# A change to a kernel

A Trainium2 kernel in Tile. Each change is traced through the code before it is run; then its result is given, and at the end why.

## The inputs

From the reference program:

~~~python
D_MODEL = 1024
BATCH = 1
SEQ = 512
DEPTH = 1
DEC_BATCH = 8
DEC_SEQ = 8
PAST_LEN = 4096
PAGE_SIZE = 128
N_HEADS = 8
HEAD_DIM = 64
N_KV = 2
HPG = N_HEADS // N_KV
D_ATT = N_HEADS * HEAD_DIM
KV_W = N_KV * HEAD_DIM
CMP_BLOCK = 32
CMP_STRIDE = 16
CMP_HIDDEN = 128
SLC_BLOCK = 64
N_SEL = 16
WINDOW = 512
Q_CHUNK = 32
S5_GROUP = 16
S5_STATE = 64
D_SSM = 512
N_SSM_GROUPS = D_SSM // S5_GROUP
N_BUCKETS = 32
MAX_DISTANCE = 128
ALPHA = (2 * DEPTH) ** 0.25
BETA = (8 * DEPTH) ** -0.25
LN_EPS = 1e-5
IN_WIDTHS = (D_ATT, KV_W, KV_W, KV_W, KV_W, KV_W, KV_W, 3 * N_HEADS, D_ATT, D_SSM, D_SSM, 2 * D_MODEL)
D_IN = sum(IN_WIDTHS)
kernel_name = 'nsa_s5_parallel_deepnorm_step'
~~~

The reference program's inputs, by name, type and shape:

~~~text
x_prompt: float32 [1, 512, 1024]
x_sample: float32 [8, 8, 1024]
cache_kv_cmp: float32 [1, 320, 128, 2, 2, 64]
cache_kv_slc: float32 [1, 320, 128, 2, 2, 64]
state_win_kv: float32 [1, 8, 512, 2, 2, 64]
state_ssm_re: float32 [1, 8, 32, 64]
state_ssm_im: float32 [1, 8, 32, 64]
page_table: int32 [8, 32]
rel_bias: float32 [32, 8]
w_in: float32 [1, 1024, 4888]
cmp_w1: float32 [1, 2, 32, 64, 128]
cmp_b1: float32 [1, 2, 128]
cmp_w2: float32 [1, 2, 128, 64]
cmp_b2: float32 [1, 2, 64]
cmp_pos: float32 [1, 2, 32, 64]
ssm_a_re: float32 [1, 32, 64]
ssm_a_im: float32 [1, 32, 64]
ssm_log_dt: float32 [1, 32]
ssm_b_re: float32 [1, 32, 64, 16]
ssm_b_im: float32 [1, 32, 64, 16]
ssm_c_re: float32 [1, 32, 16, 64]
ssm_c_im: float32 [1, 32, 16, 64]
ssm_d: float32 [1, 32, 16]
ssm_glu_w: float32 [1, 2, 512, 512]
ssm_glu_b: float32 [1, 2, 512]
w_att_out: float32 [1, 512, 1024]
w_ssm_out: float32 [1, 512, 1024]
w_o: float32 [1, 1024, 1024]
ln_g: float32 [1, 1024]
ln_b: float32 [1, 1024]
~~~

## The kernel

This version passes the check below. Parts that the changes do not touch are left out, as marked.

~~~python
import math
from contextlib import ExitStack
import numpy as np
import concourse.bass as bass
import concourse.tile as tile
from concourse import mybir
F = mybir.dt.float32
FR = mybir.dt.float32r
I32 = mybir.dt.int32
AF = mybir.ActivationFunctionType
OP = mybir.AluOpType
AX = mybir.AxisListType
PSUM = bass.MemoryType.PSUM
DRAM = bass.MemoryType.DRAM
DM = 1024
SEQ = 512
NB = 8
NT = 8
TOK = SEQ + NB * NT
NH = 8
HD = 64
ALPHA = 2.0 ** 0.25
NEG = -1e30
LZ = 640
NCB = 255
ZST = 3
EARLY = 2
OFF_Q, OFF_KV, OFF_ZA, OFF_U, OFF_ZS, OFF_GM = 0, 512, 1304, 1816, 2328, 2840
def _buckets(dist):
    n = np.maximum(dist, 0)
    nf = np.maximum(n, 1).astype(np.float32)
    large = 16 + (np.log(nf / np.float32(16)) / np.float32(math.log(8.0)) * np.float32(16)).astype(np.int32)
    return np.where(n < 16, n, np.minimum(large, 31))
# ... lines 34 to 38 left out
    def put(where, name, a):
        a = np.asarray(a, np.float32).reshape(a.shape[0], -1)
        full = np.zeros((128, a.shape[1]), np.float32)
        full[:a.shape[0]] = a
        start = sum(c.shape[1] for c in where)
        where.append(full)
        at[name] = (start, start + a.shape[1])
# ... lines 46 to 70 left out
def rr(ap, pat, **kw):
    return ap.rearrange(pat, **kw)
class Hybrid:
    def __init__(self, ctx, tc, A, O, stop=None, dbg=None):
        self.ctx, self.tc, self.nc, self.A, self.O = ctx, tc, tc.nc, A, O
        self.dbg = dbg or {}
        self.stop = stop
    def pool(self, name, bufs=1, side=None, space=None, ctx=None):
        kw = {}
        if space is not None:
            kw["space"] = space
        else:
            kw["side"] = side
        if space is not DRAM:
            kw["reuse_waits"] = "tile"
        return (ctx or self.ctx).enter_context(self.tc.tile_pool(name=name, bufs=bufs, **kw))
    def act(self, out, in_, func=AF.Copy, **kw):
        return self.nc.scalar.activation(out, in_, func, **kw)
    def after(self, ins, *others):
        for o in others:
            self.tc.add_manual_dep(ins.ins, o.ins.name, mybir.DependencyInfo(mybir.DependencyClass.Sync, mybir.DependencyReason.DATA))
    def split(self, hi, lo, src, scale=None, lo_eng=None):
        nc = self.nc
        eng = lo_eng or nc.vector
        if scale is None:
            self.act(hi, src)
            eng.tensor_tensor(lo, src, hi.bitcast(F), op=OP.subtract)
        else:
            self.act(hi, src, scale=scale)
            eng.scalar_tensor_tensor(lo, src, scale, hi.bitcast(F), op0=OP.mult, op1=OP.subtract)
    def mm3(self, out, lh, rh, start, stop, **kw):
        (lhi, llo), (rhi, rlo) = lh, rh
        mm = self.nc.tensor.matmul
        mm(out, lhi, rhi, start=start, stop=False, **kw)
        mm(out, lhi, rlo, start=False, stop=False, **kw)
        mm(out, llo, rhi, start=False, stop=stop, **kw)
    def tr(self, out, in_):
        k = in_.shape[0]
        return self.nc.tensor.transpose(out, in_, self.ident[:k, :k])
    def psum(self, tag, shape, name=None):
        return self.ps.tile(shape, F, name=name or ("p_" + tag), tag=tag, bufs=self.psbufs[tag])
    def bank(self):
        self.turn += 1
        return self.psum(self.banks[self.turn % len(self.banks)], [128, 512])
    def tap(self, name, ap):
        if name in self.dbg:
            self.nc.sync.dma_start(self.dbg[name], ap)
# ... lines 118 to 160 left out
    def constants(self):
        nc, A, cp = self.nc, self.A, self.cp
        self.c1 = cp.tile([128, _CST.shape[1]], F, name="cst")
        nc.sync.dma_start(self.c1[:], A["cst"])
        def c(name, k=128):
            a, b = _AT[name]
            return self.c1[:k, a:b]
        self.ident, self.ob, self.hm, self.cmod, self.i16 = c("ident"), c("ob"), c("hm"), c("cmod"), c("i16")
        self.c4 = c("c4")
    def tables(self):
        nc, A, cp = self.nc, self.A, self.cp
        tp = self.p0
        c2 = tp.tile([128, _CST2.shape[1]], F, name="cst2")
        nc.sync.dma_start(c2[:], A["cst2"])
        def c(name, k=128):
            a, b = _AT[name]
            return c2[:k, a:b]
        rel = tp.tile([33, 8], F, name="relx")
        nc.sync.dma_start(rel[0:32, :], A["rel_bias"])
        nc.vector.memset(rel[32:33, :], 1.0)
        v = tp.tile([8, LZ], F, name="vtab")
# ... lines 182 to 185 left out
        self.vD = self.dr.tile([8, LZ], F, name="vD")
        nc.gpsimd.dma_start(self.vD[:], v[:])
        vd = self.vD[:]
        btr = tp.tile([128, 136], F, name="btr")
# ... lines 190 to 192 left out
        bts = cp.tile([128, 136], F, name="bts")
# ... lines 194 to 196 left out
        self.bc = cp.tile([128, NCB], F, name="bc")
        nc.vector.tensor_copy(self.bc[:, 0:247], self.rel31.to_broadcast([128, 247]))
        nc.vector.tensor_copy(self.bc[:, 247:255], rr(bts[:, 0:128], "p (n s) -> p n s", s=16)[:, :, 15])
        self.bw = cp.tile([128, 4, 128], F, name="bw")
# ... lines 201 to 203 left out
        self.bl = cp.tile([128, 16, 8], F, name="bl")
        nc.vector.tensor_copy(self.bl[:], rr(bts[:, 0:128], "p (c s) -> p s c", s=16))
        self.bn = cp.tile([128, 4, 64], F, name="bn")
# ... lines 207 to 211 left out
        pt = tp.tile([32, 8], I32, name="pt")
        with nc.allow_non_contiguous_dma("page table"):
            nc.sync.dma_start(pt[:], rr(A["page_table"], "b p -> p b"))
        ptf = tp.tile([32, 8], F, name="ptf")
# ... lines 216 to 219 left out
        fi = tp.tile([128, 2, 8], F, name="fi")
        nc.vector.tensor_scalar(fi[:], pi[:], 8.0, self.cmod, op0=OP.mult, op1=OP.add)
        self.idx = cp.tile([128, 2, 8], I32, name="idx")
        nc.vector.tensor_copy(self.idx[:], fi[:])
        self.idx2 = cp.tile([128, 2, 2, 8], I32, name="idx2")
        for h in range(2):
            nc.vector.tensor_scalar(self.idx2[:, h], fi[:], 2.0, float(h), op0=OP.mult, op1=OP.add)
        px = tp.tile([32, 8, 8], F, name="ptx")
# ... lines 228 to 231 left out
        self.idx4 = cp.tile([128, 8, 8], I32, name="idx4")
# ... lines 233 to 235 left out
    def load_x(self):
        nc, A, pa = self.nc, self.A, self.pa
        self.xTh = pa.tile([128, 8, TOK], FR, name="xTh")
        self.xTl = pa.tile([128, 8, TOK], FR, name="xTl")
        self.xTs = pa.tile([128, 8, 64], F, name="xTs")
        z = self.p0.tile([128, 128], F, name="zero")
        nc.vector.memset(z[:], 0.0)
        pz = self.psum("ca", [128, 128])
        def warm(n, *behind):
            for _ in range(n):
                mm = nc.tensor.matmul(pz[:], z[:], z[:], start=True, stop=True)
                self.after(mm, *behind)
        warm(10)
        for i in range(5):
            m = 128 if i < 4 else 64
            src = rr(A["x_prompt"], "o (i p) c -> (o i) p c", p=128)[i] if i < 4 else rr(A["x_sample"], "b t c -> (b t) c")
            x = self.p0.tile([128, DM], F, name="xp", tag="xp", bufs=5)
# ... lines 253 to 268 left out
    def w_raw(self, pieces, cut=1):
        w = self.pc.tile([128, 8, 264], F, name="wraw", tag="raw", bufs=2)
        at = 0
        for c, m in pieces:
            for k in range(cut):
                ks = slice(8 // cut * k, 8 // cut * (k + 1))
                self.wdma = self.nc.sync.dma_start(w[:, ks, at:at + m], rr(self.A["w_in"], "(k p) c -> p k c", p=128)[:, ks, c:c + m])
            at += m
        return w
    def w_split(self, w, n, paired=False, cut=1, eng=None):
        self.wn += 1
        hi, lo = ((self.pa, self.pc)[self.wn % 2].tile([128, 8, 264], FR, name=nm, tag=nm, bufs=1) for nm in ("whi", "wlo"))
# ... lines 281 to 309 left out
    def inproj_u(self):
        nc, pa = self.nc, self.pa
        self.uD = self.dr.tile([TOK, 512], F, name="uD")
        for j in range(2):
            raw = self.wu if j == 0 else self.w_raw([(OFF_U + 256, 256)])
            hi, lo = self.w_split(raw, 256, cut=2 - j)
            def put(i, p):
                n = 256 if i < 4 else 128
                st = pa.tile([128, TOK], F, name="ust", tag="zst", bufs=ZST)
                self.act(st[:, 0:n], p[:, :n])
                dst = self.uD[i * 128:min(i * 128 + 128, TOK), j * 256:(j + 1) * 256]
                nc.gpsimd.dma_start(dst if i < 4 else rr(dst, "t (h c) -> h t c", h=2), st[:, 0:n])
            self.natural(raw, hi, lo, 256, put)
    def inproj_kv(self):
        nc, A, O, cp, pa = self.nc, self.A, self.O, self.cp, self.pa
        kvc = [pa.tile([128, TOK], F, name="kvc", tag="zst", bufs=ZST) for _ in range(2)]
        self.kvn = self.pk.tile([128, 4, 536], F, name="kvn")
        self.kvs = cp.tile([64, 792], F, name="kvs")
        self.kvD = self.dr.tile([SEQ, 256], F, name="kvD")
# ... lines 329 to 331 left out
            def put(i, p):
                if i == 4:
                    for h in range(2):
                        self.act(self.kvs[:, 264 * j + 132 * h:264 * j + 132 * (h + 1)], p[h * 64:(h + 1) * 64, :132])
                elif j:
                    self.act(self.kvn[:, i, 264 * j - 256:264 * j + 8], p[:, :264])
                else:
                    self.act(kvc[i // 2][:, i % 2 * 256:i % 2 * 256 + 256], p[:, :256])
                    self.act(self.kvn[:, i, 0:8], p[:, 256:264])
# ... lines 341 to 345 left out
        self.gp = cp.tile([128, 4, 24], F, name="gp")
        self.gs = cp.tile([64, 24], F, name="gs")
# ... lines 348 to 350 left out
    def kv_out(self):
        nc, A, O = self.nc, self.A, self.O
        for a in range(2):
            nc.scalar.dma_start(rr(O[3 + a], "d o (i p) k g e -> p (d o i) (k g e)", p=128), self.kvn[:, :, a * 256:(a + 1) * 256])
            nc.scalar.dma_start(rr(O[7 + a], "d b t k g e -> (d b t) (k g e)"), self.kvs[:, a * 256:(a + 1) * 256])
        win = rr(O[9], "d b w k g e -> (d b) w (k g e)")
        for b in range(NB):
            nc.scalar.dma_start(win[b, 504:512, :], self.kvs[b * 8:(b + 1) * 8, 512:768])
    def proj(self, hi, lo, u, put):
        for hf in range(2):
            p = self.bank()
            s = slice(hf * 288, hf * 288 + 288)
            c = slice(u * 128, (u + 1) * 128)
            for k in range(8):
                self.mm3(p[:, :288], (hi[:, k, c], lo[:, k, c]), (self.xTh[:, k, s], self.xTl[:, k, s]), k == 0, k == 7)
            put(s, p[:, :288])
    def inproj_q(self):
        nc, cp, pa = self.nc, self.cp, self.pa
        self.qs = self.pk.tile([128, 2, 4, SEQ], FR, name="qs")
        self.grp = [slice(g * 64, (g + 1) * 64) for g in range(2)]
        self.qb = cp.tile([128, 4, 128], F, name="qb")
# ... lines 372 to 376 left out
                def put(s, p):
                    n = min(s.stop, SEQ) - s.start
                    t = slice(s.start, s.start + n)
                    for g in range(2):
                        a, b = self.grp[g], self.grp[1 - g]
                        self.act(self.qs[a, g, r, t], p[a, :n], scale=0.125)
                        nc.vector.scalar_tensor_tensor(self.qs[b, g, r, t], p[a, :n], 0.125, self.qs[a, g, r, t].bitcast(F),
                                                       op0=OP.mult, op1=OP.subtract)
                        if s.stop > SEQ:
                            c0 = g * 32 + r * 8
                            self.act(rr(self.qb[a], "p w (b c) -> p w b c", b=2)[:, :, :, c0:c0 + 8],
                                     rr(p[a, n:], "p (w b t) -> p w b t", w=4, b=2), scale=0.125)
                self.proj(hi, lo, u, put)
    def inproj_rest(self, first, last):
        nc, pa = self.nc, self.pa
        if not first:
            self.zD = self.dr.tile([8, 128, TOK], F, name="zD")
            self.gD = self.dr.tile([16, 128, TOK], F, name="gD")
        win = rr(self.O[9], "d b w k g e -> (d b) (w k g e)")
        old = rr(self.A["state_win_kv"], "b w k g e -> b (w k g e)")
        for j2 in range(first, last):
# ... lines 398 to 406 left out
            for u in range(2):
                j = 2 * j2 + u
                st = pa.tile([128, TOK], F, name="zst", tag="zst", bufs=ZST)
                def put(s, p):
                    self.act(st[:, s], p, AF.Tanh, scale=0.5)
                    if j < 8:
                        nc.vector.scalar_tensor_tensor(st[:, s], st[:, s], 1.0, p, op0=OP.add, op1=OP.mult)
                self.proj(hi, lo, u, put)
                (nc.sync if j < 8 else nc.gpsimd).dma_start(self.zD[j] if j < 8 else self.gD[j - 8], st[:])
    def s5(self):
        nc, A, O, p5 = self.nc, self.A, self.O, self.p5
        V, G = nc.vector, nc.gpsimd
        TT, TS, ST = V.tensor_tensor, V.tensor_scalar, V.scalar_tensor_tensor
        def t5(shape, name, tag=None, bufs=1):
            return p5.tile(shape, F, name=name, tag=tag or name, bufs=bufs)
# ... lines 422 to 444 left out
        self.kD = self.dr.tile([32, 16, 240], F, name="kD")
# ... lines 446 to 453 left out
        mg, ph, k, x, x2, sv, cv, t0, t1, t2 = (t[:] for t in w)
        magic = 1.5 * 2.0 ** 23
        ki_ = p5.tile([128, 32], I32, name="ki_")
# ... lines 457 to 486 left out
        TT(sv, sv, x, op=OP.mult)
        TT(sv, sv, x, op=OP.add)
# ... lines 489 to 498 left out
        TT(x, sv, sq, op=OP.mult)
# ... lines 500 to 502 left out
        TT(sv, sv, cq, op=OP.mult)
        TT(sv, sv, t2, op=OP.add)
# ... lines 505 to 527 left out
        def cmul(o, a, b, n):
            so, sa = slice(8 - o - n + 1, 9 - o), slice(8 - a - n + 1, 9 - a)
            br = pr[:, 8 - b:9 - b, :].to_broadcast([128, n, 32])
            bi = pi[:, 8 - b:9 - b, :].to_broadcast([128, n, 32])
            TT(tt[:, :n, :], pi[:, sa, :], bi, op=OP.mult)
            TT(pr[:, so, :], pr[:, sa, :], br, op=OP.mult)
            TT(pr[:, so, :], pr[:, so, :], tt[:, :n, :], op=OP.subtract)
            TT(tt[:, :n, :], pi[:, sa, :], br, op=OP.mult)
            TT(pi[:, so, :], pr[:, sa, :], bi, op=OP.mult)
            TT(pi[:, so, :], pi[:, so, :], tt[:, :n, :], op=OP.add)
# ... lines 538 to 540 left out
        def bc(t):
            return rr(t, "p (g o) -> p g o", o=1).to_broadcast([128, 32, 16])
# ... lines 543 to 559 left out
        def powers(dst, x, y, g0, m0, mn, step=1):
            tmp = t5([128, 8, 9, 16], "wb", "wb")
            def f(t):
                return rr(t[:, g0:g0 + 8, :], "p g (o c) -> p g o c", o=1).to_broadcast([128, 8, mn, 16])
            def q(t):
                v = t[:]
                return bass.AP(tensor=v.tensor, offset=v.offset + m0 * 32 + g0, ap=[v.ap[0], [1, 8], [32 * step, mn], [0, 16]])
            TT(tmp[:, :, :mn, :], f(y), q(pi), op=OP.mult)
            TT(dst, f(x), q(pr), op=OP.mult)
            TT(dst, dst, tmp[:, :, :mn, :], op=OP.add)
        U = t5([128, 32, 96], "U")
        X = t5([128, 73, 2, 16], "X")
# ... lines 572 to 607 left out
        self.yD = self.dr.tile([32, 128, 72], F, name="yD")
        kd = self.kD[:]
        def kern(b):
# ... lines 611 to 624 left out
            T = t5([128, 8, 128], "T", "wa", 2)
# ... lines 626 to 628 left out
            return ca, T
        def read(b, ca, T):
            g0 = b * 8
            Hg = t5([128, 8, 72], "Hg", "Hg", 1)
# ... lines 633 to 678 left out
        def swap(t):
            return bass.AP(tensor=t.tensor, offset=t.offset + 16, ap=list(t.ap)[:-2] + [[-16, 2], [1, 16]])
        def turn(dst, src, k, t, n):
            m = [rr(ak[:, j, k], "p (o r) g -> p o r g", o=1).to_broadcast([128, n, 2, 16]) for j in range(2)]
            G.tensor_tensor(t[:, 0, :n], m[0], src, op=OP.mult)
            G.tensor_tensor(t[:, 1, :n], m[1], swap(src), op=OP.mult)
            G.tensor_tensor(dst, dst, t[:, 0, :n], op=OP.add)
            G.tensor_tensor(dst, dst, t[:, 1, :n], op=OP.add)
# ... lines 687 to 702 left out
        hs = t5([128, 8, 2, 16], "hs")
        p = self.psum("S", [128, 2, 128])
        for j in range(2):
            self.tr(p[:, j, :], sn[:, j, :])
        V.tensor_copy(rr(hs[:], "p b r g -> p r b g"), rr(p[:], "p r (b g) -> p r b g", b=8))
        Z, Z2 = t5([128, 2, 8, 16], "Z", "s1", 2), t5([128, 2, 8, 16], "Z2", "s1", 2)
        for ri in range(2):
            m = [rr(ak[:, j, 0, ri], "p (o g) -> p o g", o=1).to_broadcast([128, 8, 16]) for j in range(2)]
            TT(Z[:, ri], hs[:, :, ri], m[0], op=OP.mult)
            TT(Z2[:, ri], hs[:, :, 1 - ri], m[1], op=OP.mult)
        TT(Z[:], Z[:], Z2[:], op=OP.add)
        TT(Z[:], Z[:], rr(X[:, 64:72], "p b r g -> p r b g"), op=OP.add)
# ... lines 715 to 721 left out
        for b in range(4):
            read(b, *kt[b])
            if b < 2:
                kt.append(kern(b + 2))
        pf = self.psum("S", [16, 2, 128])
        for ri in range(2):
# ... lines 728 to 732 left out
    def silu2(self, kv, h, n, pool, bufs=1):
        nc = self.nc
        hs = pool.tile([128, 2, n], F, name="hs", tag="hs", bufs=bufs)
        th = pool.tile([128, 2, n], F, name="hth", tag="hth", bufs=1)
        self.act(hs[:], h, AF.Identity, bias=self.hb[:, kv:kv + 1])
        self.act(th[:], hs[:], AF.Tanh, scale=0.5)
        nc.vector.scalar_tensor_tensor(hs[:], th[:], 1.0, hs[:], op0=OP.add, op1=OP.mult)
        return hs
    def cmp_weights(self):
        nc, A, cp = self.nc, self.A, self.cp
        self.hb = cp.tile([128, 2], F, name="hb")
        self.w2 = cp.tile([128, 2, 64], F, name="w2")
        self.kb2 = cp.tile([128, 1], F, name="kb2")
        self.vb2 = cp.tile([128, 128], F, name="vb2")
        self.b1 = cp.tile([128, 2], F, name="b1c")
        self.pos = cp.tile([128, 2, 2, 8], F, name="pos")
        nc.sync.dma_start(self.w2[:], rr(A["cmp_w2"], "k h d -> h k d"))
        for g in range(2):
            nc.sync.dma_start(self.kb2[g * 64:(g + 1) * 64], rr(A["cmp_b2"][0:1], "o d -> d o"))
            b2 = A["cmp_b2"]
            nc.sync.dma_start(self.vb2[:, g * 64:(g + 1) * 64],
                              bass.AP(tensor=b2.tensor, offset=b2.offset + 64, ap=[[0, 128], [1, 64]]))
        with nc.allow_non_contiguous_dma("small vectors"):
            nc.sync.dma_start(self.b1[:], rr(A["cmp_b1"], "k h -> h k"))
        for kv in range(2):
            pn, pt = (self.p5.tile([128, 8, 32], F, name=nm, tag="s1", bufs=2) for nm in ("pn", "pt"))
# ... lines 759 to 764 left out
    def load_w1(self, dst, kv, f):
        src = rr(self.A["cmp_w1"][kv], "(f a p) (e d) h -> f a d (p e) h", f=2, a=4, e=2)
        for a in range(4):
            self.nc.sync.dma_start(dst[a * 32:(a + 1) * 32], src[f, a])
    def blocks(self, out, in_):
        self.nc.vector.transpose(out=out, in_=in_)
    def prompt(self):
        nc, A, cp, pp = self.nc, self.A, self.cp, self.pp
        V = nc.vector
        self.banks = "mm", "mm", "ca"
        bt = pp.tile([128, 8, 512], F, name="bt")
        vd = self.vD[:]
        nc.gpsimd.dma_start(bt[:], bass.AP(tensor=vd.tensor, offset=vd.offset + 1, ap=[[1, 128], [LZ, 8], [1, 512]]))
        KT = pp.tile([128, 2, 2, 512], FR, name="kth"), pp.tile([128, 2, 2, 512], FR, name="ktl")
# ... lines 779 to 786 left out
        for kv in range(2):
            ch = pp.tile([128, 4, 2, 64], F, name="ch", tag="pt", bufs=4)
# ... lines 789 to 791 left out
            xt = pp.tile([128, 8, 66], F, name="xt", tag="xt", bufs=2)
            for g in range(2):
                self.blocks(xt[:, :, g * 32:(g + 1) * 32], ch[:, :, g])
            V.tensor_copy(xt[:, :, 64:66], rr(self.pos[:, kv], "p f r -> p r f"))
            xts.append(xt)
        kczs = pp.tile([128, 2, 2, 32], FR, name="kczs")
        vcp = pp.tile([32, 128], F, name="vcp")
        nc.gpsimd.memset(vcp[:], 0.0)
        self.aD = self.dr.tile([128, 4, SEQ], F, name="aD")
        def first(kv):
            w = pp.tile([128, 16, 128], F, name="w1", tag="b8", bufs=3)
            for f in range(2):
                self.load_w1(w[:, 8 * f:8 * f + 8], kv, f)
            return w
# ... lines 806 to 814 left out
    def prompt_compress(self, kv, w1, xt, kczs, vcp):
        nc, pp = self.nc, self.pp
        V = nc.vector
# ... lines 818 to 822 left out
        ph = rr(ph[:, 0:64], "p (g n) -> p g n", g=2)[:, :, 0:31]
        sl = self.silu2(kv, ph, 31, pp)
        p2 = self.psum("S", [128, 128])
        if kv:
            for g in range(2):
                nc.tensor.matmul(p2[0:31, g * 64:(g + 1) * 64], sl[:, g, :], self.w2[:, 1, :], start=True, stop=True)
            V.scalar_tensor_tensor(vcp[0:31, :], p2[0:31, :], 0.5, self.vb2[0:31, :], op0=OP.mult, op1=OP.add)
            return
        kcz = pp.tile([128, 32], F, name="kcz", tag="bcp")
        nc.gpsimd.memset(kcz[:], 0.0)
        nc.gpsimd.memset(kczs[:, :, 1].bitcast(F), 0.0)
        for g in range(2):
            nc.tensor.matmul(p2[g * 64:(g + 1) * 64, 0:31], self.w2[:, 0, :], sl[:, g, :], start=True, stop=True)
        self.act(kcz[:, 0:31], p2[:, 0:31], AF.Identity, bias=self.kb2[:], scale=0.5)
        for g in range(2):
            a, b = self.grp[g], self.grp[1 - g]
# ... lines 839 to 841 left out
    def split_keys(self, hi, lo, src):
        for g in range(2):
            a, b = self.grp[g], self.grp[1 - g]
            self.act(hi[a, g], src[a])
            self.act(hi[b, g], src[a])
            self.nc.vector.tensor_tensor(lo[a, g], src[a], hi[a, g].bitcast(F), op=OP.subtract)
    def prompt_scores(self, out, g, r, q, hi, lo):
        mm, t = self.nc.tensor.matmul, slice(q, q + 128)
        mm(out, self.qs[:, g, r, t], hi, start=True, stop=False)
        mm(out, self.qs[:, g, r, t], lo, start=False, stop=True)
    def prompt_tile(self, i, KT, kczs, vcp, bt):
        nc, pp = self.nc, self.pp
        V = nc.vector
        def small(name, n=8):
            return pp.tile([128, n], F, name=name, tag=name, bufs=2)
# ... lines 857 to 861 left out
        for br in range(2):
            P4s = []
            for g in range(2):
                P4 = pp.tile([128, 4, 512], F, name="P4", tag="b8", bufs=3)
                P4s.append(P4)
                mx, sm = (small(nm)[:, 0:4] for nm in ("amx", "asm"))
                for r in range(4):
                    p = self.psum("S", [128, 512])
                    self.prompt_scores(p[:, :n], g, r, q0, KT[0][:, br, g, :n], KT[1][:, br, g, :n])
                    back = bass.AP(tensor=bv.tensor, offset=bv.offset + 512 * (g * 4 + r) + n - 1, ap=[bv.ap[0], [-1, n]])
                    V.tensor_tensor_reduce(out=P4[:, r, :n], in0=p[:, :n], in1=back, scale=1.0,
                                           scalar=NEG, op0=OP.add, op1=OP.max, accum_out=mx[:, r:r + 1])
                V.tensor_scalar(mx[:], mx[:], -1.0, None, op0=OP.mult)
                for r in range(4):
                    self.act(P4[:, r, :n], P4[:, r, :n], AF.Exp, bias=mx[:, r:r + 1], accum_out=sm[:, r:r + 1])
                V.reciprocal(sm[:], sm[:])
                V.tensor_tensor(sm[:], sm[:], rr(self.gp[:, i], "p (h k) -> p h k", k=3)[:, g * 4:g * 4 + 4, 1 + br], op=OP.mult)
                for r in range(4):
                    if r < 1:
                        self.act(P4[:, r, :n], P4[:, r, :n], scale=sm[:, r:r + 1])
                    else:
                        V.tensor_scalar(P4[:, r, :n], P4[:, r, :n], sm[:, r:r + 1], None, op0=OP.mult)
            for kt in range(i + 1):
                PTs = []
                for g in range(2):
# ... lines 887 to 889 left out
                    PT = pp.tile([128, 512], F, name="pt", tag="pt", bufs=4)
                    done = self.act(PT[:], pt[:])
                    PTs.append(PT)
                c0 = 256 * br + 128
                for g in range(2):
                    mm = nc.tensor.matmul(acc[gr[g]], self.kvn[:, kt, c0 + g * 64:c0 + (g + 1) * 64], PTs[g][:], start=br == 0 and kt == 0,
                                          stop=False, skip_group_check=True)
                    if g == 0:
                        self.after(mm, done)
            yield
        nb = min(31, 7 + 8 * i)
        bcp = pp.tile([128, 4, 2, 32], F, name="bcp", tag="bcp")
# ... lines 902 to 905 left out
        for r in range(4):
            for g in range(2):
                nc.tensor.matmul(p[:, r, g], self.qs[:, g, r, q0:q0 + 128], rr(kczs[:, g], "p k n -> p (k n)"), start=True, stop=True)
        pc = pp.tile([128, 8, 32], F, name="pc", tag="pc", bufs=1)
        pv = rr(p[:], "p r g n -> p (r g) n")
        V.tensor_tensor(pc[:], pv[:, :, 32:64], rr(bcp[:], "p r g n -> p (r g) n"), op=OP.add)
        V.tensor_tensor(pc[:], pc[:], pv[:, :, 0:32], op=OP.add)
        mx, sm = small("amx"), small("asm")
        V.tensor_reduce(mx[:], pc[:], axis=AX.X, op=OP.max)
        V.tensor_scalar(mx[:], mx[:], -1e28, None, op0=OP.max)
        def b32(t):
            return rr(t, "p (h o) -> p h o", o=1).to_broadcast([128, 8, 32])
# ... lines 918 to 927 left out
        for g in range(2):
# ... lines 929 to 931 left out
            pcTs.append(pp.tile([32, 512], F, name="pcT", tag="pt", bufs=4))
            done = self.act(pcTs[g][:], rr(pt[:], "n r q -> n (r q)"))
        for g in range(2):
            mm = nc.tensor.matmul(acc[gr[g]], vcp[:, gr[g]], pcTs[g][:], start=False, stop=True, skip_group_check=True)
            if g == 0:
                self.after(mm, done)
        st = pp.tile([128, 4, 128], F, name="ast", tag="ast", bufs=1)
# ... lines 939 to 941 left out
    def gather(self, out, cache, idx):
        src = rr(self.A[cache], "n (k s) v g d -> (n k) (s v g d)", s=out.shape[1])
        self.nc.gpsimd.indirect_dma_start(
            out=rr(out, "c s v g d -> c (s v g d)"), out_offset=None, in_=src,
            in_offset=bass.IndirectOffsetOnAxis(ap=idx, axis=0))
    def compress_setup(self):
        nc, A, pw = self.nc, self.A, self.pw
        self.w1s = [[pw.tile([128, 16, 128], FR, name=f"w1{nm}{kv}") for nm in ("h", "l")] for kv in range(2)]
        for kv, (hi, lo) in enumerate(self.w1s):
            raw = pw.tile([128, 16, 128], F, name="w1r", tag="xt", bufs=2)
# ... lines 952 to 956 left out
        for i in range(2):
            e = [pw.tile([128, 2, 2, 130], FR, name=f"ev{nm}{i}") for nm in ("h", "l")]
            for t in e:
                nc.gpsimd.memset(t[:].bitcast(F), 0.0)
            self.evs.append(e)
        for _ in self.compress_half(1, NB):
            pass
    def compress_gather(self, u):
        b, q = divmod(u, 4)
        G = self.pc.tile([128, 2, 4, 2, 2, 64], F, name="gc", tag="raw", bufs=2)
        for t in range(2):
            self.gather(G[:, t], "cache_kv_cmp", self.idx4[:, 2 * q + t, b:b + 1])
        return G
    def compress_rows(self, h):
        return [(self.pw if h else self.pc).tile([128, 8, 2, 128], F, name="xt", tag="xt" if h else nm, bufs=h + 1) for nm in ("whi", "wlo")]
    def compress_blocks(self, xs, u, G):
        for t in range(2):
            at = (2 * (u % 2) + t) * 32
            for kv in range(2):
                for g in range(2):
                    self.blocks(xs[kv][:, :, g, at:at + 32], G[:, t, :, kv, g])
                    yield
    def compress_half(self, j, ahead):
        xs = self.compress_rows(j % 2)
        self.xs.append(xs)
        for u in (2 * j, 2 * j + 1):
            yield from self.compress_blocks(xs, u, self.G.pop(0))
            if u + 2 < 4 * ahead:
                self.G.append(self.compress_gather(u + 2))
    def first_layer(self, kv, h, x, acc):
        for k2 in range(4):
            self.evn += 1
            xt = self.evs[self.evn % 2]
            self.split(xt[0][:, :, :, 1:129], xt[1][:, :, :, 1:129], x[:, 2 * k2:2 * k2 + 2])
            for r in range(2):
                for f in range(2):
                    wj = 8 * f + 2 * k2 + r
                    to, at, n = (126, 0, 130) if h and f else (128 * h, 1 + f, 128)
                    self.mm3(acc[:, :, to:to + n], (self.w1s[kv][0][:, wj, :], self.w1s[kv][1][:, wj, :]),
                             (xt[0][:, r, :, at:at + n], xt[1][:, r, :, at:at + n]),
                             h == 0 and wj == 0, h == 1 and wj == 15, skip_group_check=True)
            yield
    def second_layer(self, kv, sl, p2, out):
        nc, V = self.nc, self.nc.vector
        p2 = p2[:, kv]
        if kv == 0:
            for g in range(2):
                nc.tensor.matmul(rr(p2[g * 64:(g + 1) * 64], "p t d -> p (t d)")[:, 0:255], self.w2[:, 0, :], sl[:, g, :],
                                 start=True, stop=True)
            V.memset(out[:, 255:256], 0.0)
            self.act(out[:, 0:255], rr(p2, "p t d -> p (t d)")[:, 0:255], AF.Identity, bias=self.kb2[:], scale=0.5)
        else:
            for t in range(2):
                m = 128 - t
                for g in range(2):
                    nc.tensor.matmul(p2[:m, t, g * 64:(g + 1) * 64], sl[:, g, t * 128:t * 128 + m], self.w2[:, 1, :],
                                     start=True, stop=True)
                V.scalar_tensor_tensor(out[:m, t], p2[:m, t], 0.5, self.vb2[:m, :], op0=OP.mult, op1=OP.add)
    def compress(self, store):
        late = None
        for j in range(2 * NB):
            b, h = divmod(j, 2)
            w = b // 2
            rows = self.compress_half(j + 1, NB) if 0 < j < 2 * NB - 1 else iter(())
            if not h:
                accs = [self.psum("mm", [128, 2, 256]) for _ in range(2)]
            xs = self.xs.pop(0)
            for kv in range(2):
                for k, _ in enumerate(self.first_layer(kv, h, xs[kv], accs[kv])):
                    for _ in range(3 if kv + k == 0 else 2):
                        next(rows, None)
                    if k == 1 and late:
                        self.second_layer(*late)
                        late = None
                    if k == 3 and h:
                        if w not in store:
                            store[w] = [self.pb.tile([128, 2] + [256] * (1 - v) + [2, 128] * v, F, name=nm, tag=nm, bufs=1)
                                        for v, nm in enumerate(("kc", "vc"))]
                        sl = self.silu2(kv, accs[kv][:, :, 0:255], 255, self.pw, 2)
                        if not kv:
                            p2 = self.psum("ca", [128, 2, 2, 128])
                        late = kv, sl, p2, store[w][1][:, :, b % 2] if kv else store[w][0][:, b % 2]
                    yield
            for _ in rows:
                pass
        self.second_layer(*late)
    def attend_setup(self):
        nc, A, cp, pb = self.nc, self.A, self.cp, self.pb
        p = self.psum("tr", [128, 2, 64])
        for br in range(2):
            self.tr(p[:, br, :], self.kvs[:, 256 * (br + 1):256 * (br + 1) + 128])
        self.kn = pb.tile([128, 2, 64], F, name="kn")
        self.act(self.kn[:], p[:])
        selt = pb.tile([64, 4, 128], F, name="selt", tag="P", bufs=3)
        a, b = _AT["selt"]
        self.selt_dma = nc.sync.dma_start(rr(selt[:], "p q r -> p (q r)"), A["cst2"][0:64, a:b])
        p = self.psum("S", [128, 4, 24])
        for w in range(4):
            nc.tensor.matmul(p[:, w, :], selt[:, w, :], self.gs[:], start=True, stop=True)
        t = pb.tile([128, 4, 3, 8], F, name="gtmp", tag="pcs", bufs=1)
        self.gr = pb.tile([128, 4, 3], F, name="gr")
        for w in range(4):
            nc.vector.tensor_tensor(t[:, w], rr(p[:, w, :], "p (h k) -> p k h", k=3),
                                    rr(self.hm, "p (o h) -> p o h", o=1).to_broadcast([128, 3, 8]), op=OP.mult)
        nc.vector.tensor_reduce(rr(self.gr[:], "p w k -> p (w k)"), rr(t[:], "p w k h -> p (w k) h"), axis=AX.X, op=OP.add)
        self.ats = cp.tile([128, 4, 64], F, name="ats")
    def col(self, name, n=1):
        return self.pb.tile([128, n], F, name=name, tag=name, bufs=2)
    def pair_mm(self, out, keys, w, done=None):
        for b in range(2):
            r = slice(b * 64, (b + 1) * 64)
            mm = self.nc.tensor.matmul(out[r], self.qb[:, w, r], keys[b], start=True, stop=True)
            if b == 0 and done is not None:
                self.after(mm, done)
    def pv(self, acc, PT, vals, start, stop):
        for b in range(2):
            for g in range(2):
                r = slice(b * 64 + g * 32, b * 64 + g * 32 + 32)
                self.nc.tensor.matmul(acc[r], PT[:, r], vals(b)[:, g * 64:(g + 1) * 64], start=start, stop=stop, skip_group_check=True)
    def branch(self, w, keys, vals, groups, add, new, name, left=None):
        nc, pb = self.nc, self.pb
        V = nc.vector
        P = [pb.tile([128, 8, 128], F, name="P", tag="P", bufs=3) for _ in range((groups + 1) // 2)]
        def tiles(gi):
            return P[gi // 2][:, gi % 2 * 4:gi % 2 * 4 + 4]
        nadd = sum(len(add(gi)) for gi in range(groups)) + (new is not None)
        mx = self.col("mx" + name, nadd)
        at = 0
        for gi in range(groups + 1):
            if gi:
                was, done = kts, done_at
            if gi < groups:
                kts = []
                for b in range(2):
                    pk = self.psum("tr", [128, 512])
                    for k in range(4):
                        self.tr(pk[:, k * 128:k * 128 + 128], keys(b, gi * 4 + k))
                    kt = pb.tile([128, 512], F, name="kt", tag="kt", bufs=4)
                    done_at = self.act(kt[:], pk[:])
                    kts.append(kt[:])
            if gi:
                p = self.psum("S", [128, 4, 128])
                self.pair_mm(rr(p[:], "p k c -> p (k c)"), was, w, done)
                for c0, c1, m in add(gi - 1):
                    V.tensor_tensor_reduce(out=tiles(gi - 1)[:, :, c0:c1], in0=p[:, :, c0:c1], in1=m, scale=1.0, scalar=NEG,
                                           op0=OP.add, op1=OP.max, accum_out=mx[:, at:at + 1])
                    at += 1
            if gi < groups:
                yield 1
        if new is not None:
            p = self.psum("S", [128, 64])
            nc.tensor.matmul(p[:], self.qb[:, w, :], self.kn[:, new, :], start=True, stop=True)
            Pn = pb.tile([128, 64], F, name="Pn", tag="Pn", bufs=2)
            V.tensor_tensor_reduce(out=Pn[:], in0=p[:], in1=self.bn[:, w, :], scale=1.0, scalar=NEG,
                                   op0=OP.add, op1=OP.max, accum_out=mx[:, at:at + 1])
        nm = self.col("nm" + name)
        V.tensor_reduce(nm[:], mx[:], axis=AX.X, op=OP.max, negate=True)
        ng = (groups + 1) // 2
        sm = self.col("sm" + name, ng + (new is not None))
        for h in range(ng):
            v = P[h][:, 0:min(8, groups * 4 - h * 8)]
            self.act(v, v, AF.Exp, bias=nm[:], accum_out=sm[:, h:h + 1])
        if new is not None:
            self.act(Pn[:], Pn[:], AF.Exp, bias=nm[:], accum_out=sm[:, ng:ng + 1])
        s = self.col("s" + name)
        V.tensor_reduce(s[:], sm[:], axis=AX.X, op=OP.add)
        yield 3 if groups > 1 else 2
        acc = self.psum("acc", [128, 64])
        for gi in range(groups + 1):
            if gi:
                was = PT
            if gi < groups:
# ... lines 1129 to 1131 left out
                PT = pb.tile([128, 4, 128], F, name="pt", tag="pt", bufs=3)
                self.act(PT[:], pt[:])
            if gi == groups - 1 and new is not None:
                pt = self.psum("tr", [64, 128])
                self.tr(pt[:], Pn[:])
                pnt = pb.tile([64, 128], F, name="pnt", tag="pnt", bufs=2)
                self.act(pnt[:], pt[:])
            if gi:
                for k in range(4):
                    self.pv(acc, was[:, k], lambda b: vals(b, gi * 4 - 4 + k), gi == 1 and k == 0, gi == groups and k == 3 and new is None)
                if left:
                    left(gi)
            if gi < groups:
                yield 1
        if new is not None:
            c0 = 256 * (new + 1) + 128
            self.pv(acc, pnt[:], lambda b: self.kvs[:, c0:c0 + 128], False, True)
        t = pb.tile([128, 64], F, name="dg" + name, tag="diag", bufs=4)
        self.act(t[:], acc[:])
        return t, nm, s
    def window_gather(self, w):
        wn = self.pb.tile([128, 2, 4, 256], F, name="wn", tag="g8", bufs=5)
        self.nc.gpsimd.dma_start(rr(wn[:], "q b k c -> q b (k c)"),
                                 rr(self.A["state_win_kv"], "b (q k) v g d -> q b (k v g d)", k=4)[:, 2 * w:2 * w + 2])
        return wn
    def past_gather(self, w, t, h):
        out = []
        for b in range(2):
            out.append(self.pb.tile([128, 8, 2, 2, 64], F, name="g8", tag="g8", bufs=5))
            self.gather(out[-1][:], "cache_kv_slc", self.idx2[:, h, t, 2 * w + b:2 * w + b + 1])
        return out
    def window(self, w):
        wn = self.wn_rows
        out = yield from self.branch(w, lambda b, k: wn[:, b, k, 0:128], lambda b, k: wn[:, b, k, 128:256], 1,
                                     lambda gi: [(0, 128, self.bw[:])], 1, "w")
        if w < NB // 2 - 1:
            self.wn_rows = self.window_gather(w + 1)
        return out
    def attend(self, w, store):
        nc, A, pb = self.nc, self.A, self.pb
        V = nc.vector
        TT, TS, ST = V.tensor_tensor, V.tensor_scalar, V.scalar_tensor_tensor
        if w == NB // 2 - 1:
            ow, nw, sw = yield from self.window(w)
        kc, vc = store.pop(w)
        p = self.psum("S", [128, 256])
        self.pair_mm(p[:], [kc[:, b] for b in range(2)], w)
        pc = pb.tile([128, 256], F, name="pcs", tag="pcs", bufs=1)
        mx, sc = self.col("mxc"), self.col("smc")
        V.memset(pc[:, 255:256], 0.0)
        V.tensor_tensor_reduce(out=pc[:, 0:255], in0=p[:, 0:255], in1=self.bc[:], scale=1.0, scalar=NEG,
                               op0=OP.add, op1=OP.max, accum_out=mx[:])
        TS(mx[:], mx[:], -1.0, None, op0=OP.mult)
        self.act(pc[:, 0:255], pc[:, 0:255], AF.Exp, bias=mx[:], accum_out=sc[:])
        yield 2
        V.reciprocal(sc[:], sc[:])
        TS(pc[:, 0:255], pc[:, 0:255], sc[:], None, op0=OP.mult)
        p = self.psum("S", [128, 256])
        nc.tensor.matmul(p[:], self.ob, pc[:], start=True, stop=True)
        iv = pb.tile([128, 64, 4], F, name="iv", tag="iv", bufs=1)
        self.act(rr(iv[:], "p j i -> p (j i)"), p[:])
# ... lines 1193 to 1195 left out
        pct = pb.tile([128, 2, 128], F, name="pct", tag="pct", bufs=1)
# ... lines 1197 to 1203 left out
        V.max(out=m8[:], in_=a[:])
        V.match_replace(out=c[:], in_to_replace=m8[:], in_values=a[:], imm_value=-1.0)
        m8 = self.col("m8", 8)
        V.max(out=m8[:], in_=c[:])
        V.memset(m8[:, 5:8], -5.0)
        V.match_replace(out=a[:], in_to_replace=m8[:], in_values=c[:], imm_value=-1.0)
        TS(a[:], a[:], 0.0, NEG, op0=OP.is_ge, op1=OP.mult)
        mk = pb.tile([128, 64, 4], F, name="mk", tag="mk", bufs=1)
        TS(mk[:, 1:63, :], rr(a[:], "p (j o) -> p j o", o=1).to_broadcast([128, 62, 4]), self.rel31, None, op0=OP.add)
        V.tensor_copy(mk[:, 0, :], self.rel31.to_broadcast([128, 4]))
        ml = pb.tile([128, 16, 8], F, name="ml", tag="ml", bufs=2)
# ... lines 1215 to 1218 left out
        for t in range(2):
            m = 128 - t
            self.pv(acc, pct[:m, t], lambda b: vc[:m, t, b], t == 0, t == 1)
        oc = pb.tile([128, 64], F, name="dgc", tag="diag", bufs=4)
        self.act(oc[:], acc[:])
# ... lines 1224 to 1226 left out
        for t in range(2):
            G = self.past
            def left(gi):
                if gi % 2:
                    return
                if gi == 2:
                    self.past = []
                if t == 0:
                    self.past.append(self.past_gather(w, 1, gi // 2 - 1))
                elif w < NB // 2 - 1:
                    self.past.append(self.past_gather(w + 1, 0, gi // 2 - 1))
            def add(gi):
                m = rr(mkc[:, t * 128:(t + 1) * 128], "p (o c) -> p o c", o=1)
                if t == 0:
                    return [(0, 128, m.to_broadcast([128, 4, 128]))]
                return [(0, 120, m[:, :, 0:120].to_broadcast([128, 4, 120])), (120, 128, ml[:, gi * 4:gi * 4 + 4, :])]
            part, nm, sm = yield from self.branch(w, lambda b, k: rr(G[k // 8][b][:, k % 8, 0], "c g d -> c (g d)"),
                                                  lambda b, k: rr(G[k // 8][b][:, k % 8, 1], "c g d -> c (g d)"),
                                                  4, add, 0 if t == 1 else None, f"s{t}", left)
            parts.append(part)
            V.tensor_copy(nms[:, t:t + 1], nm[:])
            V.tensor_copy(ss[:, t:t + 1], sm[:])
            if t == 0 and w < NB // 2 - 1:
                ow, nw, sw = yield from self.window(w)
        yield 2
        f = self.col("f", 2)
        nmin = self.col("nmin")
        TT(nmin[:], nms[:, 0:1], nms[:, 1:2], op=OP.min)
        self.act(f[:], nms[:], AF.Exp, bias=nmin[:], scale=-1.0)
        TT(ss[:], ss[:], f[:], op=OP.mult)
        TT(ss[:, 0:1], ss[:, 0:1], ss[:, 1:2], op=OP.add)
# ... lines 1258 to 1263 left out
        o = pb.tile([128, 64], F, name="o", tag="o", bufs=2)
# ... lines 1265 to 1273 left out
    def weave(self, main, other, total, first=0):
        for i, n in enumerate(main):
            for _ in range(min(n, total) if i >= first else 0):
                next(other)
                total -= 1
        for _ in range(total):
            next(other)
    def sample(self, c0):
        store = {}
        self.py = self.pool("loads", side="left")
        with ExitStack() as c2:
            self.pb = self.pool("attend", side="left", ctx=c2)
            steps = self.compress(store)
            for _ in range(32):
                next(steps)
# ... lines 1289 to 1291 left out
            for w in range(3):
                self.weave(self.attend(w, store), steps, 32)
            for _ in steps:
                pass
            c0.close()
            with ExitStack() as c1:
                self.pd = self.pool("out", side="right", ctx=c1)
                steps = self.ssm_out()
                self.weave(self.attend(3, store), steps, 32, 4)
                next(steps, None)
                c2.close()
# ... lines 1303 to 1305 left out
    def weight_tiles(self):
        return [p.tile([128, 8, 128], d, name=nm, tag=nm, bufs=2)
                for p, nm, d in ((self.py, "or", F), (self.pd, "oh", FR), (self.pd, "ol", FR))]
    def weights(self, pieces):
        w, hi, lo = self.weight_tiles()
        at = 0
        for src, n in pieces:
            with self.tc.issue_after(self.selt_dma.ins):
                self.wdma = self.nc.sync.dma_start(w[:, at:at + n, :] if n > 1 else w[:, at, :], src)
            at += n
        self.split(hi[:, :at], lo[:, :at], w[:, :at])
        return hi, lo
    def ring(self, d=FR):
        t = self.pd.tile([128, 2 * TOK], d, name="ring", tag="ring", bufs=9)
        return t[:, 0:TOK], t[:, TOK:], t[:, SEQ:SEQ + 128]
    def pair(self, i):
        return [self.pd.tile([128, TOK], FR, name=f"{nm}{i}", tag=f"{nm}{i}")[:] for nm in ("ah", "al")]
    def scratch(self, name):
        return self.pd.tile([128, TOK], F, name=name, tag="w", bufs=6)
    def ssm_out(self):
        nc, A, pd = self.nc, self.A, self.pd
        V, G = nc.vector, nc.gpsimd
        TT, TS, ST = V.tensor_tensor, V.tensor_scalar, V.scalar_tensor_tensor
# ... lines 1329 to 1334 left out
        bg = pd.tile([128, 2, 4], F, name="bg")
# ... lines 1336 to 1339 left out
        for ct in range(4):
            y = self.py.tile([128, TOK], F, name="y", tag="y", bufs=4)
# ... lines 1342 to 1349 left out
        sh, sl = [], []
# ... lines 1351 to 1389 left out
    def output(self):
        nc, A, O, pd, pe = self.nc, self.A, self.O, self.pd, self.pe
        V, G = nc.vector, nc.gpsimd
        TT, TS, ST = V.tensor_tensor, V.tensor_scalar, V.scalar_tensor_tensor
        self.banks = "mm", "mm", "ca", "acc"
        ah, al = [], []
        zs = pd.tile([128, 4, NB * NT], F, name="zs")
# ... lines 1397 to 1399 left out
        for r in range(4):
            a = self.py.tile([128, TOK], F, name="a", tag="y", bufs=4)
# ... lines 1402 to 1434 left out
        WO = [[pe.tile([128, 8, 512], FR, name=nm, tag="wo", bufs=4) for nm in ("woh", "wol")] for _ in range(2)]
        for c in range(8):
            w = pe.tile([128, 8, 128], F, name="wor", tag="x", bufs=3)
# ... lines 1438 to 1441 left out
        lng, lnb = (pe.tile([128, DM], F, name=nm) for nm in ("lng", "lnb"))
# ... lines 1443 to 1445 left out
        eps = pe.tile([128, 1], F, name="eps")
        G.memset(eps[:], 1e-5)
        for i in (0, 4, 1, 2, 3):
            m = 128 if i < 4 else 64
            x = pe.tile([128, DM], F, name="x", tag="x", bufs=3)
# ... lines 1451 to 1454 left out
            st = pe.tile([128, 4, 6], F, name="st", tag="st", bufs=2)
# ... lines 1456 to 1472 left out
            mv = pe.tile([128, 2], F, name="mv", tag="mv", bufs=2)
            V.bn_aggr(out=mv[:m], in_=st[:m])
            rs = pe.tile([128, 1], F, name="rs", tag="rs", bufs=2)
# ... lines 1476 to 1484 left out
TCKW = {"schedule_with_timeline_sim": True}
_INS = ("x_prompt", "x_sample", "cache_kv_cmp", "cache_kv_slc", "state_win_kv", "state_ssm_re", "state_ssm_im",
# ... lines 1487 to 1489 left out
_WHOLE = ("x_prompt", "x_sample", "page_table", "rel_bias")
_KV = (2, 2, HD)
_OUTS = ((1, SEQ, DM), (NB, NT, DM), (1, 1, SEQ) + _KV, (1, 1, SEQ) + _KV, (1, 1, SEQ) + _KV, (1, 1, 32, 64), (1, 1, 32, 64),
         (1, NB, NT) + _KV, (1, NB, NT) + _KV, (1, NB, 512) + _KV, (1, NB, 32, 64), (1, NB, 32, 64))
def kernel(**inputs):
# ... lines 1495 to 1501 left out
    A = {}
    for name, a in arrays.items():
        ap = nc.dram_tensor(name, a.shape, mybir.dt.from_np(a.dtype), kind="ExternalInput").ap()
        A[name[3:] if name.startswith("in_") else name] = ap
    O = [nc.dram_tensor(f"out_{i}", shape, F, kind="ExternalOutput").ap() for i, shape in enumerate(_OUTS)]
# ... lines 1507 to 1511 left out
~~~

## The check

Each version is built for the chip and then run in the instruction-level simulator with its race detector on. The run must end, and the outputs must be finite and agree with the reference within bounds. A version can fail by a data race, a semaphore race, a deadlock, NaN or inf, wrong values, a read of memory that it has not written, or a refusal by the build. The simulator fills memory that was never written with NaN and refuses most reads of bytes that still belong to an earlier tile. Tile gives a tile its slot at its first write; tiles of one tag take their slots in the order in which the code first writes them, while other ready work may be reordered; a deadlock over slots is found when the kernel is built. The race detector takes semaphore waits and drains, with what follows from them, as order. Queue order serves between TensorE's matmuls and transposes, except in the row-tile case below; on another engine it does not order a compute instruction's write after an earlier compute instruction's read, whatever the distance. It also counts as data races, when nothing orders them, two engines on one PSUM bank and 32-partition quadrant, reads included; two matmuls from different row tiles of one tiling mode into one bank and quadrant; and two Pool instructions in which different Q7 cores both read or both write the same 16 partitions, the cores being counted from each operand's start partition. A wait on an engine's compute instruction covers its earlier compute instructions. Most reads of SBUF or PSUM bytes last written under another tensor's name are refused, padding included.

## Change 1, to the kernel above

~~~diff
--- before.py
+++ after.py
@@ -996,24 +996,24 @@
                              (xt[0][:, r, :, at:at + n], xt[1][:, r, :, at:at + n]),
                              h == 0 and wj == 0, h == 1 and wj == 15, skip_group_check=True)
             yield
-    def second_layer(self, kv, sl, p2, out):
+    def second_layers(self, sk, sv, keys, vals):
         nc, V = self.nc, self.nc.vector
-        p2 = p2[:, kv]
-        if kv == 0:
+        p2 = self.psum("ca", [128, 512])
+        pk, pv = p2[:, 0:255], rr(p2[:, 256:512], "p (t d) -> p t d", t=2)
+        for g in range(2):
+            nc.tensor.matmul(pk[g * 64:(g + 1) * 64], self.w2[:, 0, :], sk[:, g, :], start=True, stop=True)
+        for t in range(2):
+            m = 128 - t
             for g in range(2):
-                nc.tensor.matmul(rr(p2[g * 64:(g + 1) * 64], "p t d -> p (t d)")[:, 0:255], self.w2[:, 0, :], sl[:, g, :],
+                nc.tensor.matmul(pv[:m, t, g * 64:(g + 1) * 64], sv[:, g, t * 128:t * 128 + m], self.w2[:, 1, :],
                                  start=True, stop=True)
-            V.memset(out[:, 255:256], 0.0)
-            self.act(out[:, 0:255], rr(p2, "p t d -> p (t d)")[:, 0:255], AF.Identity, bias=self.kb2[:], scale=0.5)
-        else:
-            for t in range(2):
-                m = 128 - t
-                for g in range(2):
-                    nc.tensor.matmul(p2[:m, t, g * 64:(g + 1) * 64], sl[:, g, t * 128:t * 128 + m], self.w2[:, 1, :],
-                                     start=True, stop=True)
-                V.scalar_tensor_tensor(out[:m, t], p2[:m, t], 0.5, self.vb2[:m, :], op0=OP.mult, op1=OP.add)
+        V.memset(keys[:, 255:256], 0.0)
+        self.act(keys[:, 0:255], pk, AF.Identity, bias=self.kb2[:], scale=0.5)
+        for t in range(2):
+            m = 128 - t
+            V.scalar_tensor_tensor(vals[:m, t], pv[:m, t], 0.5, self.vb2[:m, :], op0=OP.mult, op1=OP.add)
     def compress(self, store):
-        late = None
+        late, hs = None, [None, None]
         for j in range(2 * NB):
             b, h = divmod(j, 2)
             w = b // 2
@@ -1025,21 +1025,20 @@
                 for k, _ in enumerate(self.first_layer(kv, h, xs[kv], accs[kv])):
                     for _ in range(3 if kv + k == 0 else 2):
                         next(rows, None)
-                    if k == 1 and late:
-                        self.second_layer(*late)
+                    if k == 1 and kv == 0 and late:
+                        self.second_layers(*late)
                         late = None
                     if k == 3 and h:
                         if w not in store:
                             store[w] = [self.pb.tile([128, 2] + [256] * (1 - v) + [2, 128] * v, F, name=nm, tag=nm, bufs=1)
                                         for v, nm in enumerate(("kc", "vc"))]
-                        sl = self.silu2(kv, accs[kv][:, :, 0:255], 255, self.pw, 2)
-                        if not kv:
-                            p2 = self.psum("ca", [128, 2, 2, 128])
-                        late = kv, sl, p2, store[w][1][:, :, b % 2] if kv else store[w][0][:, b % 2]
+                        hs[kv] = self.silu2(kv, accs[kv][:, :, 0:255], 255, self.pw, 2)
+                        if kv:
+                            late = *hs, store[w][0][:, b % 2], store[w][1][:, :, b % 2]
                     yield
             for _ in rows:
                 pass
-        self.second_layer(*late)
+        self.second_layers(*late)
     def attend_setup(self):
         nc, A, cp, pb = self.nc, self.A, self.cp, self.pb
         p = self.psum("tr", [128, 2, 64])
~~~

### Trace

**Step 1. The diff, hunk by hunk.**
- `second_layer` becomes `second_layers(self, sk, sv, keys, vals)`. One call takes its own `p2 = self.psum("ca", [128, 512])`. `pk` is columns 0:255 and `pv` is columns 256:512 viewed as [128, 2, 128].
- The key matmuls (two) and value matmuls (four) all come first. The `V.memset` of key column 255, the ScalarE copy of `pk` and two VectorE copies of `pv` follow.
- `compress` starts with `late, hs = None, [None, None]`.
- The pending call now runs only at `k == 1 and kv == 0 and late`. Before, it ran at `k == 1` of either `kv`.
- At `k == 3 and h`, `hs[kv]` stores the `silu2` result, and `late` is set only for kv = 1. The old `p2` allocation at kv = 0 is gone.
- The tail call after the loop becomes `self.second_layers(*late)`.

**Step 2. Shapes and the PSUM bank.** `p2` is 512 fp32, which is 2048 bytes: one bank, and the same size as the old [128, 2, 2, 128]. `pk` receives `sk[:, g, :]`, 255 columns, at partitions 0-63 and 64-127. `pv[:m, t, g*64:...]` receives `sv[:, g, t*128:t*128+m]` with m = 128 and 127, so the highest source column is 254 of 255. Every slice is in range.

**Step 3. Does one `start=True` matmul damage another's result in this bank?** The Trainium skill's PSUM page says that such a flag clears the written bits of the bank and quadrants but leaves the data. Each of the six matmuls is a complete group over its own columns or partitions, and none accumulates later. The results stay. All six contract over 128 partitions, so none is in a different row tile.

**Step 4. Do ScalarE reading `pk` and VectorE reading `pv` collide?** They touch one bank and all quadrants, and such reads would count as a race if unordered. Both go through the single tile `p2`, and Tile's bank tracking serializes two engines on a bank within one tensor. The operands are fp32 with one PSUM input each (`vb2` is in SBUF). That suspicion closes on `p2` being one tile.

**Step 5. Is a `hs` buffer reused while it waits?** `silu2(..., self.pw, 2)` gives tag `hs` two slots.
- For b = 0, at j = 1, kv = 0 takes one and kv = 1 takes the other.
- Both are read by `second_layers` at j = 2, kv = 0, k = 1.
- The next `silu2` is traced at j = 3, kv = 0, k = 3, after those reads.

Two slots suffice, and no wait runs backwards. The last pair, from j = 15, is consumed by the tail call.

**Step 6. When are the keys written, counted in yields?** `first_layer` yields four times, and `compress` yields once for each, so each j gives 2 × 4 = 8 yields and 16 values of j give 128. The number of a yield is 8j + 4kv + k + 1.

Before the change:
- Keys for b = 1 (j = 3): `late` is set at kv = 0, k = 3, and the call runs at kv = 1, k = 1, ahead of yield 30.
- Values for b = 1: `late` is set ahead of yield 32, and the call runs at j = 4, kv = 0, k = 1, ahead of yield 34.

After the change:
- Keys and values for b = 1: `late` is set ahead of yield 32. The call runs at j = 4, kv = 0, k = 1, ahead of yield 34.

The keys have moved from yield 30 to yield 34.

**Step 7. Who reads the keys, and at which count?** `sample` runs `for _ in range(32): next(steps)`. It therefore stops at yield 32, with `late` for b = 1 set and not executed. Then comes `self.weave(self.attend(w, store), steps, 32)` with w = 0.

`weave` iterates `main` first: `for i, n in enumerate(main)` runs `attend` to its first yield before any `next(other)`. For w = 0 the window branch at the top is skipped, because `w == NB // 2 - 1` is 0 == 3. Next come:
- `kc, vc = store.pop(w)`
- `self.pair_mm(p[:], [kc[:, b] for b in range(2)], w)`

`pair_mm` issues a matmul with `keys[b]` for b = 0 and b = 1. The first `yield 2` stands after that. So the matmul reading all 256 columns of `kc[:, 1]` is traced at count 32, two yields before `second_layers` writes them.

**Step 8. Could the omitted lines of `sample` (three, before the loop over w) advance `steps`?** They are not printed. The printed counts are 32 + 3 × 32 = 128, exactly all yields, and `weave` calls `next(other)` with no default. An advance of one more step there would raise StopIteration in the third weave. They cannot supply the two missing steps.

**Step 9. Does anything else write `kc[:, 1]` for w = 0?** The tile is made at j = 1, when `w not in store`. b = 0 writes `kc[:, 0]` at j = 2, which gives the tile its slot. `kc[:, 1]`, its column 255 included, is written only by `second_layers` for b = 1. No memset covers the tile. Tile builds dependencies from the order of the code, so the later write becomes a write after this read, and nothing turns the read into a wait. The bytes are either never written or last written under another tensor's name, and the simulator refuses or poisons such a read.

**Step 10. Do later trips and the values show the same fault?**
- w = 1 starts at count 64, j = 7 finished, with b = 3 pending: the same missing keys.
- w = 2 starts at 96, with b = 5 pending: the same.
- w = 3 starts after `for _ in steps: pass`, which runs the tail call: complete.
- Values: `attend` reads `vc` only after its first `yield 2`, which advances to count 34 and executes the pending call. They are in time, as before.

A slot cycle over `kc` (bufs=1) does not arise: the tile for w = 1 is first written at j = 6, after every w = 0 access in code order.

**Step 11. Weighing.** The bank sharing, the `hs` slots and the operand shapes hold. The fault is the postponed key layer: `pair_mm` for w = 0 reads `kc[:, 1]` before any instruction writes it, and this is fixed by the order of the code on every schedule. NaN downstream would only be the consequence of that read. The forecast is a failure by a read of unwritten or foreign bytes in the first attend.

Verdict before the run: it reads memory that it has not written, or goes out of bounds (chance of passing: 3 in 100).

### Result

The version read memory that it had not written, or went out of bounds.

~~~text
RuntimeError: Attempt to read data for sbuf tensor kc_4853 (id: 387) accessed memory that's potentially conflicting with
  - qs_1713 (line 369, 
~~~

## Trying a fix

Steps 7 and 9 found it: the refused read of `kc_4853`, over bytes tied to `qs_1713` in the cut message, fits `pair_mm` at count 32, while `second_layers` for b = 1 waits for yield 34. The joint call must run before yield 32; b = 3 and 5 likewise need 64 and 96.

~~~diff
--- before.py
+++ after.py
@@ -1014,5 +1014,5 @@
             V.scalar_tensor_tensor(vals[:m, t], pv[:m, t], 0.5, self.vb2[:m, :], op0=OP.mult, op1=OP.add)
     def compress(self, store):
-        late, hs = None, [None, None]
+        hs = [None, None]
         for j in range(2 * NB):
             b, h = divmod(j, 2)
@@ -1026,7 +1026,4 @@
                     for _ in range(3 if kv + k == 0 else 2):
                         next(rows, None)
-                    if k == 1 and kv == 0 and late:
-                        self.second_layers(*late)
-                        late = None
                     if k == 3 and h:
                         if w not in store:
@@ -1035,9 +1032,8 @@
                         hs[kv] = self.silu2(kv, accs[kv][:, :, 0:255], 255, self.pw, 2)
                         if kv:
-                            late = *hs, store[w][0][:, b % 2], store[w][1][:, :, b % 2]
+                            self.second_layers(*hs, store[w][0][:, b % 2], store[w][1][:, :, b % 2])
                     yield
             for _ in rows:
                 pass
-        self.second_layers(*late)
     def attend_setup(self):
         nc, A, cp, pb = self.nc, self.A, self.cp, self.pb
~~~

The joint call now runs ahead of yields 32, 64, 96 and 128, so each `attend` finds both batches' keys and values written. The one bank and two `hs` slots stay. The next pair's first writes move from yield 50 to 48, closer to the reads of the single `kc` and `vc` slots; `attend(0)` reads `vc` likely near count 34 to 36, so a slot cycle is unlikely. TensorE waits on the second `hs` sooner, which is order only. Chance of passing: 89 in 100.

The patched version passed the check.

The pass confirms that writing both layers before yields 32, 64 and 96 ends the refused read; the patched version was not run on a chip. This cures the fault and keeps the joint call and its single bank. It gives up the delay behind the next `first_layer` steps, in which TensorE had other work queued between `silu2` and the second layer. Where `attend(0)` reads `vc` was a guess at left-out lines. No other place needs mending.

## Why change 1 failed

Tile orders a read behind writes traced before it and never behind a later one; that follows from how it builds dependencies in code order. Before the change, the key layer had its own call at kv = 1, k = 1, two yields ahead of the handover to `attend`, and only the values came after it, where the first `yield 2` still let them in. The cut message names the tensor `kc_4853` but not the reading line, so that the first `attend` is the reader rests on the count of the yields. A chip would be harmed too: the matmul would take leftover bytes as keys (not run).

The trace in hindsight. The deciding work is steps 6 and 7, which count the yields to the key write and to its first reader; both hold on a recount with 8j + 4kv + k + 1. Step 8 met the three unprinted lines of `sample` and excluded extra advances by the sum 32 + 96 = 128, without guessing. The result settles the doubt left open in step 9: the bytes were last written under another tensor's name. The w = 1 and w = 2 repeats of step 10 were not reached by the failing run; in the patched version their calls run ahead of yields 64 and 96, and that run passed.

To carry over. When a change batches or postpones writes inside a generator that another one is woven with, count the yields up to the new write and up to the consumer's first read, since Tile makes no read wait for a write that the code traces later.
